# A change to a kernel

A Trainium2 kernel in raw Bass. Each change is traced through the code before it is run; then its result is given, and at the end why.

## The inputs

From the reference program:

~~~python
D_MODEL = 1024
BATCH = 1
SEQ = 1024
DEPTH = 1
N_MEM = 256
HEAD_DIM = 64
N_DIL_HEADS = 8
N_FOX_HEADS = 8
DIL_WIDTH = N_DIL_HEADS * HEAD_DIM
FOX_WIDTH = N_FOX_HEADS * HEAD_DIM
MIX_WIDTH = DIL_WIDTH + FOX_WIDTH
IN_WIDTH = 3 * DIL_WIDTH + 3 * FOX_WIDTH + N_FOX_HEADS
DIL_CONFIGS = ((128, 1), (512, 4), (2048, 16))
BLOCK = 128
N_XATTN_HEADS = 4
XATTN_HEAD_DIM = D_MODEL // N_XATTN_HEADS
D_FF = 4 * D_MODEL
EPS = 1e-6
NEG = -1e30
kernel_name = "hybrid_dilated_fox_block"
_drawn_inputs = setup_inputs
def setup_inputs(seed: int = 0) -> dict:
    key = jax.random.key(seed)
    ks = jax.random.split(key, 16)
    f32 = jnp.float32
    def w(k, shape):
        return jax.random.normal(k, shape, f32) * shape[0] ** -0.5
    def gain(k):
        return 1.0 + 0.05 * jax.random.normal(k, (D_MODEL,), f32)
    return {
        "x": jax.random.normal(ks[0], (BATCH, SEQ, D_MODEL), f32),
        "mem": jax.random.normal(ks[1], (BATCH, N_MEM, D_MODEL), f32),
        "g_mix": gain(ks[2]),
        "w_in": w(ks[3], (D_MODEL, IN_WIDTH)),
        "b_forget": 0.1 * jax.random.normal(ks[4], (N_FOX_HEADS,), f32),
        "w_out": w(ks[5], (MIX_WIDTH, D_MODEL)),
        "g_xattn": gain(ks[6]),
        "g_mem": gain(ks[7]),
        "w_xq": w(ks[8], (D_MODEL, N_XATTN_HEADS * XATTN_HEAD_DIM)),
        "w_xk": w(ks[9], (D_MODEL, N_XATTN_HEADS * XATTN_HEAD_DIM)),
        "w_xv": w(ks[10], (D_MODEL, N_XATTN_HEADS * XATTN_HEAD_DIM)),
        "w_xo": w(ks[11], (N_XATTN_HEADS * XATTN_HEAD_DIM, D_MODEL)),
        "g_mlp": gain(ks[12]),
        "w_up": w(ks[13], (D_MODEL, D_FF)),
        "w_down": w(ks[14], (D_FF, D_MODEL)),
        "g_final": gain(ks[15]),
    }
def setup_inputs(seed=0):
    import zlib
    import numpy as np
    out = dict(_drawn_inputs(seed))
    spreads = {}
    factors = {'b_forget': 2.707, 'g_xattn': 8.0, 'g_mem': 7.854, 'g_mlp': 6.335}
    for name, (base, spread) in spreads.items():
        noise = np.random.default_rng([zlib.crc32(name.encode()), seed]).standard_normal(out[name].shape)
        drawn = base * np.exp(spread * noise) if base else spread * noise
        out[name] = __import__('jax').numpy.asarray(drawn.astype(out[name].dtype))
    for name, factor in factors.items():
        out[name] = (out[name] * factor).astype(out[name].dtype)
    return out
~~~

## The kernel

This version passes the check below. Parts that the changes do not touch are left out, as marked.

~~~python
import math
from contextlib import ExitStack
import numpy as np
import concourse.bass as bass
from concourse import mybir
P = 128
T = 1024
D = 1024
KT = D // P
TT = T // P
HALF = 512
N_MEM = 256
MT = N_MEM // P
HEAD = 64
PAIRS = 8
STEPS = 16
# ... lines 17 to 24 left out
V_, Q_, K_, GATE_ = range(4)
PAIR_TILES = ((V_, 0), (V_, 1), (Q_, 0), (K_, 0), (Q_, 1), (K_, 1))
FIRST_TILES = ((V_, 0), (Q_, 0), (K_, 0), (GATE_, 0), (GATE_, 1), (V_, 1), (Q_, 1), (K_, 1))
PRODUCTS = 3 * KT
KEY_BLOCKS = (1, 2, 3, 8, 1, 8, 2, 7, 4, 7, 3, 6, 4, 6, 5, 5)
STEP = tuple((KEY_BLOCKS[:u].count(n), n - 1) for u, n in enumerate(KEY_BLOCKS))
S_BLOCKS = 11
def gaps():
    room = []
    for u in range(STEPS):
        n, n1 = KEY_BLOCKS[u], KEY_BLOCKS[(u + 1) % STEPS]
        first = 1.0 + 0.15 * n
        room += [first, max(0.2, 2.3 + 0.18 * n1 - 0.07 * n - first)]
    return room
def pair_steps(has_next):
    room = gaps()
    total = PRODUCTS * len(PAIR_TILES) if has_next else 0
    order = []
    done = early = 0
    complete = None
    for u in range(STEPS):
        if u + 1 < STEPS or has_next:
            order.append(("QK", u + 1))
        order.append(("T", u))
        if u in VT_STEPS and has_next:
            order.append(("VT", VT_STEPS.index(u)))
        if u == 0:
            order.append(("last", len(PAIR_TILES) - 1))
        if complete is not None:
            order.append(("tile", complete))
            complete = None
        for part in range(2):
            upto = round(total * sum(room[:2 * u + part + 1]) / sum(room))
            while done < upto:
                j, r0 = divmod(done, PRODUCTS)
                r1 = min(PRODUCTS, r0 + upto - done)
                order.append(("G", j, r0, r1))
                if r1 == PRODUCTS:
                    complete = j
                done += r1 - r0
            if not has_next:
                if u in Y_STEPS:
                    order.append(("Y", 2 * Y_STEPS.index(u) + part))
                elif u > Y_STEPS[-1] and part == 0:
                    upto = round(EARLY_PRODUCTS * (u - Y_STEPS[-1]) / (STEPS - 1 - Y_STEPS[-1]))
                    while early < upto:
                        t, r0 = divmod(early, Y_PRODUCTS)
# ... lines 72 to 79 stand in the diff
           ("T", 2), ("O", 0, 0), ("N", 4), ("S", 5),
           ("T", 3), ("O", 0, 1), ("N", 5), ("S", 6),
           ("T", 4), ("O", 1, 0), ("N", 6), ("S", 7),
           ("T", 5), ("O", 1, 1), ("N", 7),
           ("T", 6), ("O", 2, 0), ("T", 7), ("O", 2, 1), ("O", 3, 0), ("O", 3, 1)]
Q_LAST = ((0, 0), (1, 0), (0, 1), (1, 1))
Y_STEPS = (1, 2, 3, 4, 5, 6, 7, 8)
Y_PRODUCTS = 3 * (PAIRS - 1)
EARLY_PRODUCTS = 2 * Y_PRODUCTS - 4
VT_STEPS = (8, 10)
def hybrid_layer(nc, x, mem, g_mix, w_in, b_forget, w_out, g_xattn, g_mem, w_xq, w_xk, w_xv, w_xo,
                 g_mlp, w_up, w_down, g_final, ident_c, masks_c, bias_c, out):
    f32, f32r = mybir.dt.float32, mybir.dt.float32r
    ALU, ACT, AX = mybir.AluOpType, mybir.ActivationFunctionType, mybir.AxisListType
    x_t = x[0].rearrange("(t p) d -> t p d", p=P)
    out_t = out[0].rearrange("(t p) d -> t p d", p=P)
    mem_t = mem[0].rearrange("(t p) d -> t p d", p=P)
    def k_rows(w):
        return w.rearrange("(k p) n -> p k n", p=P)
    w_in_k, w_out_k, w_xq_k, w_xk_k, w_xv_k, w_xo_k, w_up_k = map(
        k_rows, (w_in, w_out, w_xq, w_xk, w_xv, w_xo, w_up))
    op_rows = nc.dram_tensor("op_rows", (D_FF // 256, 7, 2, P, HALF), f32).ap()
    bias_rows = nc.dram_tensor("bias_rows", (2 * PAIRS, 8, T), f32).ap()
    base = 16 * KB + 448
    def at(name, shape, dt, kb):
        return nc.alloc_sbuf_tensor_at(name, shape, dt, offset=base + int(kb * KB))
    act_hi = at("act_hi", [P, KT, T], f32r, 0)
    act_lo = at("act_lo", [P, KT, T], f32r, 32)
    X = at("X", [P, TT, D], f32, 64)
    ident = at("ident", [P, P], f32, 96)
    row_max = at("row_max", [P, 2], f32, 96.5)
    row_sum = at("row_sum", [P, 2], f32, 96.5625)
    sum_sq = at("sum_sq", [P, 2], f32, 96.625)
    var = at("var", [P, 2], f32, 96.6875)
    std = at("std", [P, 2], f32, 96.75)
    rstd0 = at("rstd0", [P, 2], f32, 96.8125)
    newt = at("newt", [P, 2, 2], f32, 96.875)
    rstd = at("rstd", [P, 2], f32, 96.9375)
    x_max = at("x_max", [P, 3, X_HEADS], f32, 97)
    x_neg = at("x_neg", [P, 3, X_HEADS], f32, 97.0625)
    x_sum = at("x_sum", [P, 3, X_HEADS], f32, 97.125)
    x_inv = at("x_inv", [P, 3, X_HEADS], f32, 97.1875)
    b_col = at("b_col", [8, 1], f32, 97.25)
    row_inv = at("row_inv", [P, 2], f32, 97.3125)
    slot_kb = [98, 106, 114, 134, 142, 150, 158, 166]
    w_hi = [at(f"w_hi{i}", [P, 1024], f32r, kb) for i, kb in enumerate(slot_kb)]
    w_lo = [at(f"w_lo{i}", [P, 1024], f32r, kb + 4) for i, kb in enumerate(slot_kb)]
    raw = [at(f"raw{i}", [P, 1024], f32, 122 + 4 * i) for i in range(2)]
    sets = [[134 + 32 * a + 16 * h for h in range(2)] for a in range(2)]
    qhl = [[at(f"qhl{a}{h}", [P, T], f32r, sets[a][h]) for h in range(2)] for a in range(2)]
    khh = [[at(f"khh{a}{h}", [P, T], f32r, sets[a][h] + 4) for h in range(2)] for a in range(2)]
    qb_ = [[at(f"qb{a}{h}", [HEAD + 4, T], f32r, sets[a][h] + 8) for h in range(2)] for a in range(2)]
    klb = [[at(f"klb{a}{h}", [HEAD + 4, T], f32r, sets[a][h] + 12) for h in range(2)] for a in range(2)]
# ... lines 133 to 139 stand in the diff
    raw_first = [at(f"raw_first{i}", [P, 1024], f32, 198 + 4 * i) for i in range(2)]
    gate_raw = at("gate_raw", [P, 1024], f32, 178)
    gate_hi = at("gate_hi", [P, 1024], f32r, 182)
    gate_lo = at("gate_lo", [P, 1024], f32r, 186)
    gate_z = at("gate_z", [8, T], f32, 190)
    gate_e = at("gate_e", [8, T], f32, 194)
    cum = at("cum", [8, T], f32, 202)
    cum_hi = at("cum_hi", [8, T], f32r, 166)
    cum_lo = at("cum_lo", [8, T], f32r, 170)
    a_hn = [at(f"a_hn{i}", [P, D], f32, 166 + 4 * i) for i in range(2)]
    a_gain = at("a_gain", [P, D], f32, 174)
    c_hn = [at(f"c_hn{i}", [P, D], f32, 174 + 4 * i) for i in range(2)]
    c_gain = at("c_gain", [P, D], f32, 182)
    x_hn = [at(f"x_hn{i}", [P, D], f32, kb) for i, kb in enumerate((186, 202))]
    x_gain = at("x_gain", [P, D], f32, 198)
    m_gain = at("m_gain", [P, D], f32, 186)
    m_in = at("m_in", [P, D], f32, 130)
    mT_hi = at("mT_hi", [P, KT, N_MEM], f32r, 190)
    mT_lo = at("mT_lo", [P, KT, N_MEM], f32r, 198)
    kx = at("kx", [P, KT, N_MEM], f32, 150)
    vx = at("vx", [P, MT, D], f32, 98)
    vxT = at("vxT", [P, 2, N_MEM], f32, 130)
    qx = at("qx", [P, KT, T], f32, 158)
    Sx = [at(f"Sx{i}", [P, X_HEADS, N_MEM], f32, kb) for i, kb in enumerate((106, 110, 130))]
    pTx = [at(f"pTx{i}", [P, 2 * X_HEADS, 2 * P], f32, 190 + 8 * i) for i in range(2)]
    a_sq = [at(f"a_sq{j}", [P, HALF], f32, 98 + 2 * j) for j in range(4)]
    a_sum = [at(f"a_sum{j}", [P, HALF], f32, 150 + 2 * j) for j in range(4)]
    a_hi = [at(f"a_hi{i}", [P, HALF], f32r, 158 + 4 * i) for i in range(7)]
    a_lo = [at(f"a_lo{i}", [P, HALF], f32r, 160 + 4 * i) for i in range(7)]
    early, late = slice(0, HALF), slice(HALF, T)
    def quarter_at(name, dt, kb):
        return at(name, [P, 4, HALF], dt, kb)[:]
    act_late = at("act_late", [P, KT, T], f32, 32)
    B11, B21 = quarter_at("qB11", f32, 186), quarter_at("qB21", f32, 122)
    B12, B22 = act_late[:, 0:4, late], act_late[:, 4:8, late]
    SB, shared = quarter_at("qSB", f32, 98), quarter_at("shared", f32, 194)
    opA = [(act_hi[:, 0:4, early], act_hi[:, 4:8, early]), (act_lo[:, 0:4, early], act_lo[:, 4:8, early]),
           (act_hi[:, 0:4, late], act_hi[:, 4:8, late])]
    opB = [(quarter_at(f"opB{i}_hi", f32r, kb), quarter_at(f"opB{i}_lo", f32r, kb + 8)) for i, kb in enumerate((134, 106))]
    f_hn = [at(f"f_hn{i}", [P, D], f32, 150 + 4 * i) for i in range(4)]
    f_gain = at("f_gain", [P, D], f32, 130)
    f_sq = at("f_sq", [P, D], f32, 166)
    with ExitStack() as ctx:
        def sem(name):
            return ctx.enter_context(nc.semaphore(name))
        psS = [ctx.enter_context(nc.psum_tensor(f"psS{i}", [P, 1024], f32)) for i in range(2)]
        psG = [ctx.enter_context(nc.psum_tensor(f"psG{i}", [P, HALF], f32)) for i in range(2)]
        psO = ctx.enter_context(nc.psum_tensor("psO", [P, 2, HALF], f32))
        psX = [psS[0][:], psS[1][:], psO[:].rearrange("p a n -> p (a n)")]
# ... lines 189 to 219 left out
        max_done = sem("max_done")
        exp_done = sem("exp_done")
        inv_done = sem("inv_done")
        tr_done = sem("tr_done")
        pT_done = sem("pT_done")
        pv_done = sem("pv_done")
        o_out = sem("o_out")
# ... lines 227 to 263 left out
        def S_of(u):
            n = KEY_BLOCKS[u % STEPS]
# ... lines 266 to 269 left out
        SPLIT_AT = {("T", 2): 1, ("PV", 6): 2, ("PV", 13): 3}
# ... lines 271 to 279 left out
        LAST_COL = (PAIRS - 1) * P
# ... lines 281 to 304 left out
        DOWN_GROUPS = D_FF // T
# ... lines 306 to 310 left out
        def sums_count(g, name):
            order = ("T1", "T2", "T3", "T4") if g == DOWN_GROUPS - 1 else ("T1", "T2", "T4", "T3")
            return 4 * g + order.index(name) + 1
# ... lines 314 to 316 left out
        def part_bank(n, s):
            low = (psS[0][:, 0:HALF], psS[0][:, HALF:T], psS[1][:, 0:HALF], psS[1][:, HALF:T])
            high = (psG[0][:], psG[1][:], psO[:, 0, :], psO[:, 1, :])
# ... lines 320 to 322 left out
        def y_part(e):
            if e < 2 * TT:
                t, part = divmod(e, 2)
                n = 4 - part
                return psG[part][:, 0:n * P].rearrange("p (k t) -> p k t", t=P), slice(4 * part, 4 * part + n), slice(t * P, (t + 1) * P)
            i = e - 2 * TT
            return psS[i][:, 0:HALF], PAIRS - 1, slice(i * HALF, (i + 1) * HALF)
# ... lines 330 to 334 left out
        def _(sp):
# ... lines 336 to 343 left out
            def bias(heads, par):
                for h, head in enumerate(heads):
                    for side, dst in ((0, qb_), (1, klb)):
                        rows4 = bias_rows[bass.ds(head, 1), 4 * side:4 * side + 4, :].rearrange("o r n -> (o r) n")
                        sp.dma_start(dst[par][h][HEAD:HEAD + 4, :].bitcast(f32), rows4).then_inc(bias_loaded[par], 16)
# ... lines 349 to 368 left out
            for i in range(2):
                cols_i = slice(MASK_COL + i * P, MASK_COL + (i + 1) * P)
# ... lines 371 to 399 left out
            def out_block(m):
                if m == 4:
                    sp.wait_ge(pv_done, PAIRS * STEPS)
# ... lines 403 to 440 left out
            def op_load(n):
                g, kind = part_kind(n)
                i = OPS.index(DOWN[kind][0])
                sp.wait_ge(op_stored[i], 32 * 4 * (g + 1))
                for part in range(2):
                    src = op_rows[4 * g:4 * g + 4, i, part, :, :].rearrange("k p n -> p k n")
                    sp.dma_start(opA[n % 3][part].bitcast(f32), src).then_inc(op_loaded[n % 3], 16)
# ... lines 448 to 462 left out
            for n in range(N_PARTS - 3):
# ... lines 464 to 466 left out
                if g + 1 < DOWN_GROUPS:
# ... lines 468 to 471 left out
                    elif pos == 3:
# ... lines 473 to 476 left out
                    elif pos == 4:
# ... lines 478 to 485 left out
        def _(pool):
            with pool.Fori(0, QUADS) as q:
                for i in range(7):
                    pool.wait_ge(a_lo_done, q * 7 + (i + 1))
                    for part, src in enumerate((a_hi[i], a_lo[i])):
                        dst = op_rows[bass.ds(q, 1), i, part, :, :].rearrange("o p n -> (o p) n")
                        pool.dma_start(dst, src[:].bitcast(f32)).then_inc(op_stored[i], 16)
        @block.tensor
        def _(pe):
            def split_products(dst, parts, last_inc=None):
                n = len(parts)
                for k, (sh, sl, mh, ml) in enumerate(parts):
                    nc.tensor.matmul(dst, sh, mh, start=(k == 0), stop=False)
                    nc.tensor.matmul(dst, sh, ml, start=False, stop=False)
                    mm = nc.tensor.matmul(dst, sl, mh, start=False, stop=(k == n - 1))
                return mm
            def col_block(slot_hi, slot_lo, k):
                return slot_hi[:, k * P:(k + 1) * P], slot_lo[:, k * P:(k + 1) * P]
            def proj(j, chunk, half, r0, r1, slots):
                for r in range(r0, r1):
                    k, part = divmod(r, 3)
# ... lines 507 to 509 left out
                    a, b = ((hi, mh), (hi, ml), (lo, mh))[part]
                    mm = nc.tensor.matmul(psG[j % 2][:], a, b, start=(r == 0), stop=(r == 23))
                    if r == 23:
                        mm.then_inc(tile_done, 1)
            def scores(par, h, qb, u):
                n = (qb + 1) * P
                rows_q = slice(qb * P, (qb + 1) * P)
                for c in range(0, n, HALF):
                    dst = psS[u % 2][:, c:min(n, c + HALF)]
                    keys = slice(c, min(n, c + HALF))
                    nc.tensor.matmul(dst, qhl[par][h][:, rows_q], khh[par][h][:, keys], start=True, stop=False)
                    mm = nc.tensor.matmul(dst, qb_[par][h][:, rows_q], klb[par][h][:, keys], start=False, stop=True)
                mm.then_inc(qk_done, 1)
            def v_transposes(i, region):
                for b in range(4):
                    c = (4 * i + b) * P
                    mm = nc.tensor.transpose(psS[region][:, HALF + b * P:HALF + (b + 1) * P], vT[:, c:c + P], ident[:])
                mm.then_inc(vt_done, 1)
            def norm_tr(n, src):
# ... lines 529 to 531 left out
                for k in range(KT):
                    mm = nc.tensor.transpose(psS[n % 2][:, k * P:(k + 1) * P], src[:, k * P:(k + 1) * P], ident[:])
                mm.then_inc(n_tr, 1)
# ... lines 535 to 537 left out
            def first_tile(part):
                tok = slice(part * 256, (part + 1) * 256)
                mm = split_products(psG[0][:, tok], [(*col_block(w_hi[0], w_lo[0], k), act_hi[:, k, tok], act_lo[:, k, tok]) for k in range(KT)])
                if part:
                    mm.then_inc(tile_done, 1)
# ... lines 543 to 570 left out
            def out_product(t, r):
                k, part = divmod(r, 3)
                tok, cs = slice(t * P, (t + 1) * P), slice((k % 2) * HALF, (k % 2 + 1) * HALF)
                hi, lo = w_hi[OUT_SLOTS[k // 2]][:, cs], w_lo[OUT_SLOTS[k // 2]][:, cs]
                a, b = ((act_hi, hi), (act_hi, lo), (act_lo, hi))[part]
# ... lines 576 to 583 left out
            def pair_pe(p, par, has_next):
                for ev in pair_steps(has_next):
                    kind, u = ev[0], ev[1]
                    h, qb = STEP[u % STEPS]
                    if kind == "T":
                        pe.wait_ge(exp_done, p * 16 + (u + 1))
                        for b in range(qb + 1):
                            mm = nc.tensor.transpose(psS[u % 2][:, b * P:(b + 1) * P], S_of(u)[:, b * P:(b + 1) * P], ident[:])
                        mm.then_inc(tr_done, 1)
                    elif kind == "QK":
                        if u >= 2:
                            pe.wait_ge(pT_done, p * 16 + (u - 1))
                        if u == STEPS:
                            pe.wait_ge(tile_out, body_tile(p, 3))
                            pe.wait_ge(bias_loaded[1 - par], bias_count(p, par))
                            scores(1 - par, 0, 0, u)
                        else:
                            if u == 3:
                                pe.wait_ge(tile_out, body_tile(p, -1))
                                pe.wait_ge(vt_out, p * 2 + 2)
                            elif u == 14 and has_next:
                                pe.wait_ge(vt_out, p * 2 + 4)
                            scores(par, h, qb, u)
                    elif kind == "Y":
                        t, part = divmod(u, 2)
                        if u == 0:
                            pe.wait_ge(o_out, p * 16)
                            pe.wait_ge(tile_out, body_tile(p, -1))
                        if u >= 2:
                            pe.wait_ge(y_lo, u - 1)
                        for b in range(4 - part):
                            k = 4 * part + b
                            mm = nc.tensor.transpose(psG[part][:, b * P:(b + 1) * P], X[:, t, k * P:(k + 1) * P], ident[:])
                        mm.then_inc(yt_done, 1)
                    elif kind == "P":
                        early_products(*ev[1:])
                    elif kind == "VT":
                        if u == 0:
                            pe.wait_ge(tile_out, body_tile(p, 1))
                        else:
                            pe.wait_ge(vt_out, p * 2 + 3)
                        v_transposes(u, 0)
                    elif kind == "G":
                        j, r0, r1 = ev[1:]
                        chunk, half = PAIR_TILES[j]
                        if r0 == 0:
                            pe.wait_ge(tile_out, body_tile(p, j - 2))
                            if half == 0:
                                pe.wait_ge(lo_done, p * 3 + (3 + chunk + 1))
                        slot = pair_slot(par, chunk)
                        proj(j, 0, half, r0, r1, [(w_hi[slot], w_lo[slot])])
                    elif kind == "PV":
                        if u == 0:
                            pe.wait_ge(vt_out, p * 2 + 2)
                        pe.wait_ge(pT_done, p * 16 + (u + 1))
# ... lines 639 to 645 stand in the diff
                if isinstance(p, int):
                    return 64 * ((p + 1) // 2 + 1)
                return (p + (2 + par)) * 32
            with pe.Fori(0, 3) as it:
                for par in range(2):
                    pair_pe(it * 2 + par, par, True)
            pair_pe(6, 0, True)
            pair_pe(7, 1, False)
            def token_tile(psum, t, slots4):
                parts = []
                for k in range(KT):
                    i = slots4[k // 2]
                    cs = slice((k % 2) * HALF, (k % 2 + 1) * HALF)
                    tok = slice(t * P, (t + 1) * P)
                    parts.append((act_hi[:, k, tok], act_lo[:, k, tok], w_hi[i][:, cs], w_lo[i][:, cs]))
                return split_products(psum[:], parts)
            def residual_product(g0, block0, w_slots, n0, hn, halves, before):
                for half in halves:
                    for t in range(TT):
                        g = g0 + half * TT + t
                        before(half, t)
                        if t == 0:
                            pe.wait_ge(lo_done, B_BLOCKS + block0 + 4 * half + 4)
                        pe.wait_ge(tile_out, g - 1)
                        token_tile(psG[g % 2], t, w_slots[4 * half:4 * half + 4]).then_inc(tile_done, 1)
                        if half and t >= 2:
                            norm_tr(n0 + t - 2, hn[(n0 + t) % 2])
            def last_y_transposes(i):
                pe.wait_ge(o_out, PAIRS * STEPS - (3, 0)[i])
                pe.wait_ge(pT_done, PAIRS * STEPS - 1 + i)
                for b in range(4):
                    mm = nc.tensor.transpose(psS[i][:, b * P:(b + 1) * P], X[:, 4 * i + b, LAST_COL:D], ident[:])
                mm.then_inc(yt_done, 1)
            last_y_transposes(0)
            early_products(1, EARLY_PRODUCTS - Y_PRODUCTS, Y_PRODUCTS)
            last_y_transposes(1)
            for t in range(TT):
                if t == 0:
                    pe.wait_ge(y_lo, 2 * TT + 1)
                if t == TT // 2:
                    pe.wait_ge(y_lo, Y_PARTS)
                if t >= 2:
                    pe.wait_ge(tile_out, G_OUT + t - 1)
                for r in range(Y_PRODUCTS if t < 2 else 0, PRODUCTS):
                    mm = out_product(t, r)
                mm.then_inc(tile_done, 1)
            def before_out(half, t):
                if t == 1:
# ... lines 694 to 709 left out
            def xv_step(c, i, last):
# ... lines 711 to 716 left out
                for b in range(MT):
                    mm = nc.tensor.transpose(psO[:, i, b * P:(b + 1) * P], vxT[:, i, b * P:(b + 1) * P], ident[:])
                mm.then_inc(tile_done, 1)
# ... lines 720 to 728 left out
            def q_tile(i, half, bank):
                tok = slice(half * HALF, (half + 1) * HALF)
# ... lines 731 to 742 left out
            def x_scores(t):
# ... lines 744 to 749 left out
                for h in range(X_HEADS):
                    for c in range(2):
                        mm = nc.tensor.matmul(psX[t % 3][:, h * N_MEM:(h + 1) * N_MEM], qx[:, 2 * h + c, t * P:(t + 1) * P],
                                              kx[:, 2 * h + c, :], start=(c == 0), stop=(c == 1))
                mm.then_inc(sx_done, 1)
            def x_transposes(t):
                pe.wait_ge(sx_norm, t + 1)
                for b in range(2 * X_HEADS):
                    h, c = divmod(b, 2)
                    mm = nc.tensor.transpose(psX[t % 3][:, b * P:(b + 1) * P], Sx[t % 3][:, h, c * P:(c + 1) * P], ident[:])
                mm.then_inc(sx_tr, 1)
            def x_outputs(q, part):
                pe.wait_ge(sx_pT, 2 * q + 2)
                for h in (2 * part, 2 * part + 1):
                    g = G_PV + X_HEADS * q + h
                    pe.wait_ge(tile_out, g - 1)
                    for jj in range(2):
                        j = 2 * h + jj
                        for c in range(MT):
                            mm = nc.tensor.matmul(psG[g % 2][:, jj * 256:(jj + 1) * 256], vx[:, c, j * P:(j + 1) * P],
                                                  pTx[q % 2][:, 2 * h + c, :], start=(c == 0), stop=(c == MT - 1))
                    mm.then_inc(tile_done, 1)
            for ev in X_STEPS:
                if ev[0] == "S":
                    x_scores(ev[1])
                elif ev[0] == "T":
                    x_transposes(ev[1])
                elif ev[0] == "O":
                    x_outputs(*ev[1:])
                elif ev[0] == "Q":
# ... lines 780 to 782 left out
            def up_quad(q, par, first=False):
                for j in range(4):
# ... lines 785 to 794 left out
                    tok = slice(half * HALF, (half + 1) * HALF)
# ... lines 796 to 804 left out
            def down_part(n):
# ... lines 806 to 808 left out
                for s in range(4):
                    if n >= 2:
                        pe.wait_ge(part_out, 4 * (n - 2) + s + 1)
                    elif n == 1 and s < 2:
                        pe.wait_ge(up_out, 4 * QUADS)
                    tok = slice(s * P, (s + 1) * P)
                    for k in range(4):
                        for r, (a, b) in enumerate(((0, 0), (0, 1), (1, 0))):
                            mm = nc.tensor.matmul(part_bank(n, s), a_op[a][:, k, tok], b_op[b][:, k, :],
                                                  start=(k == 0 and r == 0), stop=(k == 3 and r == 2))
                    mm.then_inc(part_done, 1)
# ... lines 820 to 822 left out
        def _(act):
            def split_hi(dst, src, sem_, *waits):
                for s_, v in waits:
                    act.wait_ge(s_, v)
                nc.scalar.activation(dst, src, ACT.Copy).then_inc(sem_, 1)
            def sq(n, src, *waits, squares=psO[:].rearrange("p a n -> p (a n)")):
# ... lines 829 to 833 left out
            def root(n):
                i = slice(n % 2, n % 2 + 1)
                act.wait_ge(n_var, n + 1)
                nc.scalar.activation(std[:, i], var[:, i], ACT.Sqrt).then_inc(n_std, 1)
            def norm_hi(n, dst):
                act.wait_ge(n_tr, n + 1)
                nc.scalar.activation(dst, psS[n % 2][:].rearrange("p (k t) -> p k t", t=P), ACT.Copy).then_inc(n_hi, 1)
# ... lines 841 to 848 left out
                if t >= 2:
                    norm_hi(t - 2, act_tile(t - 2))
                if t == 3:
                    split_hi(w_hi[0][:], raw[0][:], hi_done, (rawB, 16))
                if t in (5, 6):
                    i = t - 5
                    split_hi((w_hi[1], first_k[0])[i][:], raw_first[i][:], hi_done, (raw_first_loaded[i], 16))
            split_hi(gate_hi[:], gate_raw[:], gate_hi_done, (gate_loaded, 16))
            def qk_hi_out(j, chunk, half, a):
                tok = slice(half * HALF, (half + 1) * HALF)
                for h in range(2):
                    src = psG[j % 2][h * HEAD:(h + 1) * HEAD, :]
                    places = (qhl[a][h][0:HEAD, tok], qb_[a][h][0:HEAD, tok]) if chunk == Q_ else \
                             (khh[a][h][0:HEAD, tok], khh[a][h][HEAD:P, tok])
                    for dst in places:
                        e = nc.scalar.activation(dst, src, ACT.Copy, scale=1.0 / math.sqrt(HEAD) if chunk == Q_ else 1.0)
                e.then_inc(qk_hi, 1)
            for j, (chunk, half) in enumerate(FIRST_TILES):
                if chunk in (Q_, K_) and j < PRO_TILES - 1:
                    act.wait_ge(tile_done, j + 1)
                    qk_hi_out(j, chunk, half, 0)
                if chunk == V_ and half == 1:
                    act.wait_ge(tile_out, 5)
                    nc.scalar.activation(gate_e[:], gate_z[:], ACT.Abs).then_inc(gate_act, 1)
                    act.wait_ge(gate_act, 1)
                    nc.scalar.activation(gate_e[:], gate_e[:], ACT.Exp, scale=-1.0).then_inc(gate_act, 1)
                    act.wait_ge(gate_act, 2)
                    nc.scalar.activation(gate_e[:], gate_e[:], ACT.Ln, bias=1.0).then_inc(gate_act, 1)
                if chunk == Q_ and half == 1:
                    split_hi(w_hi[1][:], raw[0][:], hi_done, (rawB, 32))
            def exp_step(u, value):
                act.wait_ge(max_done, value)
                nc.scalar.activation(S_of(u), S_of(u), ACT.Exp, bias=row_max[:, u % 2:u % 2 + 1], scale=-1.0,
                                     accum_out=row_sum[:, u % 2:u % 2 + 1]).then_inc(exp_done, 1)
            exp_step(0, 1)
            def block_hi(m, slot, value=None, i=None):
                if m is not None:
                    i, n = raw_of(m)
                    value = 16 * n
                act.wait_ge(rawC[i], value)
                nc.scalar.activation(w_hi[slot][:], raw[i][:], ACT.Copy).then_inc(hi_done, 1)
            def y_hi_out(e):
                act.wait_ge(yt_done, e + 1)
                src, k, tok = y_part(e)
                nc.scalar.activation(act_hi[:, k, tok], src, ACT.Copy).then_inc(y_hi, 1)
            def pair_act(p, par, has_next, splits):
                for ev in pair_steps(has_next):
                    kind, u = ev[0], ev[1]
# ... lines 897 to 903 stand in the diff
                            m = OUT_STEPS.index(u)
                            block_hi(C_OUT + m, OUT_SLOTS[m])
                    elif kind == "Y":
                        y_hi_out(u)
                    elif kind == "last":
                        act.wait_ge(tile_done, body_tile(p, -1))
                        qk_hi_out(LAST, *PAIR_TILES[LAST], par)
                    elif kind == "tile" and PAIR_TILES[u][0] != V_ and u != LAST:
                        act.wait_ge(cum_stored, 64)
                        act.wait_ge(tile_done, body_tile(p, u))
                        qk_hi_out(u, *PAIR_TILES[u], 1 - par)
                    ahead = SPLIT_AT.get((kind, u))
                    if ahead and has_next and (splits or ahead < 3):
                        act.wait_ge(tile_done, body_tile(p, {1: -1, 2: 1, 3: 4}[ahead]))
                        split_hi(w_hi[pair_slot(par, ahead)][:], raw[0][:], hi_done, (rawB, p * 48 + 16 * (ahead + 2)))
            with act.Fori(0, 3) as it:
                for par in range(2):
                    pair_act(it * 2 + par, par, True, True)
            pair_act(6, 0, True, False)
            pair_act(7, 1, False, False)
            for e in (2 * TT, 2 * TT + 1):
                y_hi_out(e)
            for m in range(4, 8):
                block_hi(C_OUT + m, OUT_SLOTS[m])
            sq(N_M, m_in[:], (m_loaded[0], 16))
            root(N_M)
            sq(N_M + 1, m_in[:], (m_loaded[1], 16))
            root(N_M + 1)
            for t in range(MT):
                norm_hi(N_M + t, mT_hi[:, :, t * P:(t + 1) * P])
            def residual_norm_act(g0, n0, extra, tiles=TT):
                for t in range(TT):
                    n = n0 + t
                    if t < tiles:
                        sq(n, X[:, t, :], (tile_out, g0 + TT + t + 1))
                        root(n)
                    if t >= 2:
                        norm_hi(n - 2, act_tile(t - 2))
                    extra(t)
            def last_norm_his(n0):
                for t in (TT - 2, TT - 1):
                    norm_hi(n0 + t, act_tile(t))
            def extra_c(t):
                if t in (2, 3):
                    block_hi(C_XK + t - 2, X_SLOTS[t - 2])
            residual_norm_act(G_OUT, N_C, extra_c, TT - 1)
            def xk_his(c):
                for i in range(2):
# ... lines 952 to 975 left out
            def x_pT(t):
# ... lines 977 to 981 left out
                nc.scalar.activation(pTx[q % 2][:, :, o:o + P], psX[t % 3].rearrange("p (b t) -> p b t", t=P), ACT.Copy).then_inc(sx_pT, 1)
            def x_out(q, part):
                for h in (2 * part, 2 * part + 1):
                    g = G_PV + X_HEADS * q + h
                    act.wait_ge(tile_done, g + 1)
                    nc.scalar.activation(act_hi[:, 2 * h:2 * h + 2, q * 256:(q + 1) * 256],
                                         psG[g % 2][:].rearrange("p (j t) -> p j t", j=2), ACT.Copy).then_inc(hi_out, 1)
            for ev in X_STEPS:
                if ev[0] == "S":
                    x_exp(ev[1])
                elif ev[0] == "T":
                    x_pT(ev[1])
                elif ev[0] == "O":
                    x_out(*ev[1:])
                elif ev[0] == "Q":
# ... lines 997 to 1009 left out
            def op_hi_out(n):
                g, kind = part_kind(n)
                name = DOWN[kind][1]
# ... lines 1013 to 1020 left out
                nc.scalar.activation(opB[n % 2][0], b_source(g, name), ACT.Copy).then_inc(op_hi, 1)
            def a_hi_out(q, name, first):
# ... lines 1023 to 1026 left out
                nc.scalar.activation(a_hi[i][:], a_tile(name)[:], ACT.Copy).then_inc(a_hi_done, 1)
# ... lines 1028 to 1054 left out
            for n in range(N_PARTS):
                if n + 1 < N_PARTS:
                    op_hi_out(n + 1)
                if n % 7 == 0:
                    g = n // 7
                    for s in range(4):
# ... lines 1061 to 1063 left out
                        nc.scalar.activation(shared[:, s, :], part_bank(n, s), ACT.Copy).then_inc(shared_set, 1)
# ... lines 1065 to 1069 left out
        def _(dve):
            def lo_part(dst, src, hi, sem_):
                nc.vector.tensor_tensor(dst, src, hi.bitcast(f32), ALU.subtract).then_inc(sem_, 1)
            def norm_var(n):
                i = slice(n % 2, n % 2 + 1)
                dve.wait_ge(n_sq, n + 1)
                nc.vector.tensor_scalar(var[:, i], sum_sq[:, i], 1.0 / D, EPS, ALU.mult, ALU.add).then_inc(n_var, 1)
            def norm_scale(n, src, dst, gain_t, *waits):
                i = slice(n % 2, n % 2 + 1)
# ... lines 1079 to 1090 left out
            def norm_lo(n, dst_lo, dst_hi):
                dve.wait_ge(n_hi, n + 1)
                lo_part(dst_lo, psS[n % 2][:].rearrange("p (k t) -> p k t", t=P), dst_hi, n_lo)
# ... lines 1094 to 1101 left out
            def tile_rest(j, chunk, half, a, hi_count):
                tok = slice(half * HALF, (half + 1) * HALF)
                if chunk == V_:
                    nc.vector.tensor_copy(vT[:, tok], psG[j % 2][:]).then_inc(tile_out, 1)
                else:
                    dve.wait_ge(qk_hi, hi_count)
                    for h in range(2):
                        src = psG[j % 2][h * HEAD:(h + 1) * HEAD, :]
                        if chunk == Q_:
                            e = nc.vector.scalar_tensor_tensor(qhl[a][h][HEAD:P, tok], src, 1.0 / math.sqrt(HEAD),
                                                               qhl[a][h][0:HEAD, tok].bitcast(f32), ALU.mult, ALU.subtract)
                        else:
                            e = nc.vector.tensor_tensor(klb[a][h][0:HEAD, tok], src, khh[a][h][0:HEAD, tok].bitcast(f32),
# ... lines 1115 to 1139 left out
            def v_out(i, a, region):
                nc.vector.tensor_copy(V[a][:, 4 * i:4 * i + 4, :],
                                      psS[region][:, HALF:2 * HALF].rearrange("p (b d) -> p b d", d=P)).then_inc(vt_out, 1)
# ... lines 1143 to 1149 left out
                if chunk == GATE_:
                    nc.vector.tensor_scalar(gate_z[:, half * HALF:(half + 1) * HALF], psG[j % 2][0:8, :], b_col[:], None,
                                            ALU.add).then_inc(tile_out, 1)
                else:
                    tile_rest(j, chunk, half, 0, {1: 1, 2: 2, 6: 3, 7: 4}.get(j))
                if j == 6:
                    block_lo(3, 1, raw[0])
                if j == 5:
                    dve.wait_ge(gate_act, 1)
                    nc.vector.tensor_scalar(gate_z[:], gate_z[:], -1.0, 0.0, ALU.mult, ALU.max).then_inc(gate_dve, 1)
                    dve.wait_ge(gate_dve, 1)
                    dve.wait_ge(gate_act, 3)
                    nc.vector.tensor_tensor(gate_z[:], gate_z[:], gate_e[:], ALU.add).then_inc(gate_dve, 1)
                    dve.wait_ge(gate_dve, 2)
                    nc.vector.tensor_tensor_scan(cum[:], gate_z[:], gate_z[:], 0.0, ALU.add, ALU.bypass).then_inc(gate_dve, 1)
                    dve.wait_ge(gate_dve, 3)
                    nc.vector.tensor_copy(cum_hi[:], cum[:]).then_inc(gate_dve, 1)
                    dve.wait_ge(gate_dve, 4)
                    nc.vector.tensor_tensor(cum_lo[:], cum[:], cum_hi[:].bitcast(f32), ALU.subtract).then_inc(gate_dve, 1)
                    dve.wait_ge(gate_dve, 5)
                    nc.vector.tensor_scalar(gate_z[:], cum_hi[:].bitcast(f32), -1.0, None, ALU.mult).then_inc(gate_dve, 1)
                    nc.vector.tensor_scalar(gate_e[:], cum_lo[:].bitcast(f32), -1.0, None, ALU.mult).then_inc(gate_dve, 1)
            def blocks(a):
                return a.rearrange("p (b k) -> p b k", k=P)
            def max_step(u, value, col):
                n = KEY_BLOCKS[u % STEPS]
                dve.wait_ge(qk_done, value)
                dve.sem_inc(max_gate, 1)
                rows = blocks(last_mask[:])[:, TT - n:TT, :] if col is None else X[:, TT - n:TT, col:col + P]
                nc.vector.tensor_tensor_reduce(out=blocks(S_of(u)), in0=blocks(psS[u % 2][:, 0:n * P]), in1=rows, scale=-1.0,
                                               scalar=3.0e38, op0=ALU.add, op1=ALU.min,
                                               accum_out=row_max[:, u % 2:u % 2 + 1]).then_inc(max_done, 1)
            for i in range(2):
                dve.wait_ge(vt_done, i + 1)
                v_out(i, 0, i)
            dve.wait_ge(mask_loaded, 32)
            max_step(0, 1, MASK_COL)
            def y_split(e):
                dve.wait_ge(y_hi, e + 1)
                src, k, tok = y_part(e)
                lo_part(act_lo[:, k, tok], src, act_hi[:, k, tok], y_lo)
            def mask_col(p):
                return MASK_COL + p // 4 * P
            def pair_dve(p, par, has_next, splits, col, next_col):
                if not has_next:
                    dve.wait_ge(last_mask_loaded, 16)
                for ev in pair_steps(has_next):
                    kind, u = ev[0], ev[1]
                    h, qb = STEP[u % STEPS]
                    if kind == "QK":
                        max_step(u, p * 16 + (u + 1), next_col if u == STEPS else col)
                    elif kind == "PV":
                        i = slice(u % 2, u % 2 + 1)
                        dve.wait_ge(exp_done, p * 16 + (u + 1))
                        nc.vector.reciprocal(row_inv[:, i], row_sum[:, i]).then_inc(inv_done, 1)
                        dve.wait_ge(inv_done, p * 16 + (u + 1))
                        dve.wait_ge(pv_done, p * 16 + (u + 1))
                        dst = X[:, qb, bass.ds(p * P + h * HEAD, HEAD)]
                        nc.vector.tensor_scalar(dst, psO[:, u % 2, 0:HEAD], row_inv[:, i], None,
                                                ALU.mult).then_inc(o_out, 1)
                    elif kind == "tile":
                        chunk, half = PAIR_TILES[u]
                        dve.wait_ge(tile_done, body_tile(p, u))
                        if chunk != V_:
                            dve.wait_ge(cum_stored, 64)
                        if u != LAST:
                            tile_rest(u, chunk, half, 1 - par, p * 4 + (4 + QK_COUNT.get(u, 0)))
                    elif kind == "Y":
                        y_split(u)
                    elif kind == "last":
                        dve.wait_ge(tile_done, body_tile(p, -1))
                        tile_rest(LAST, *PAIR_TILES[LAST], par, p * 4 + 4)
                    elif kind == "VT":
                        dve.wait_ge(vt_done, p * 2 + (u + 3))
                        v_out(u, 1 - par, 0)
                    elif kind == "T" and not has_next and u in OUT_STEPS:
                        m = OUT_STEPS.index(u)
                        later_lo(C_OUT + m, OUT_SLOTS[m])
                    ahead = SPLIT_AT.get((kind, u))
                    if ahead and has_next and (splits or ahead < 3):
                        block_lo(p * 3 + (3 + ahead), pair_slot(par, ahead), raw[0])
            for p in range(PAIRS - 1):
                pair_dve(p, p % 2, True, p < PAIRS - 2, mask_col(p), mask_col(min(p + 1, PAIRS - 2)))
            pair_dve(PAIRS - 1, 1, False, False, None, None)
            def add_residual(g, t, half):
                dve.wait_ge(tile_done, g + 1)
                cs = slice(half * HALF, (half + 1) * HALF)
                nc.vector.tensor_tensor(X[:, t, cs], X[:, t, cs], psG[g % 2][:], ALU.add).then_inc(tile_out, 1)
            for e in (2 * TT, 2 * TT + 1):
                y_split(e)
            for t in range(1, TT):
                dve.wait_ge(x_loaded[t - 1], 32)
                add_residual(G_OUT + t - 1, t - 1, 0)
                if t in (2, 3, 4, 5):
                    later_lo(C_OUT + 2 + t, OUT_SLOTS[2 + t])
                if t == 6:
                    norm_var(N_M)
                    norm_scale(N_M, m_in[:], c_hn[0], m_gain, (gain_loaded[2], 16))
            dve.wait_ge(x_loaded[TT - 1], 32)
            add_residual(G_OUT + TT - 1, TT - 1, 0)
            norm_var(N_M + 1)
            norm_scale(N_M + 1, m_in[:], c_hn[1], m_gain, (gain_loaded[2], 16))
            for t in range(MT):
                norm_lo(N_M + t, mT_lo[:, :, t * P:(t + 1) * P], mT_hi[:, :, t * P:(t + 1) * P])
            def residual_norm_dve(g0, n0, hn, gain_t, gain_sem, extra, tiles=TT):
# ... lines 1255 to 1286 left out
            def xv_out(c, i, last):
# ... lines 1288 to 1292 left out
                nc.vector.tensor_copy(vx[:, :, bass.ds(c * 256 + i * P, P)],
                                      psO[:, i, 0:N_MEM].rearrange("p (b d) -> p b d", d=P)).then_inc(tile_out, 1)
# ... lines 1295 to 1326 left out
            def x_out_lo(q, part):
                for h in (2 * part, 2 * part + 1):
                    g = G_PV + X_HEADS * q + h
                    dve.wait_ge(hi_out, X_HEADS * q + h + 1)
                    tok = slice(q * 256, (q + 1) * 256)
                    lo_part(act_lo[:, 2 * h:2 * h + 2, tok], psG[g % 2][:].rearrange("p (j t) -> p j t", j=2),
                            act_hi[:, 2 * h:2 * h + 2, tok], tile_out)
            for ev in X_STEPS:
                if ev[0] == "S":
                    x_row_max(ev[1])
                elif ev[0] == "N":
                    x_normalise(ev[1])
                elif ev[0] == "O":
                    x_out_lo(*ev[1:])
                elif ev[0] == "Q":
# ... lines 1342 to 1354 left out
            def op_lo_out(n):
                hi, lo = opB[n % 2]
                dve.wait_ge(op_hi, n + 1)
                g, kind = part_kind(n)
                nc.vector.tensor_tensor(lo, b_source(g, DOWN[kind][1]), hi.bitcast(f32), ALU.subtract).then_inc(op_done, 1)
            def sum_out(g, name):
# ... lines 1361 to 1369 left out
                elif name == "T2":
# ... lines 1371 to 1373 left out
                elif name == "T4":
# ... lines 1375 to 1482 left out
def kernel(**inputs):
# ... lines 1484 to 1487 left out
    for name in _INS:
        a = np.ascontiguousarray(inputs[name])
        arrays[f"in_{name}_dram"] = a
        args.append(nc.dram_tensor(f"in_{name}_dram", a.shape, mybir.dt.from_np(a.dtype), kind="ExternalInput").ap())
    for name, a in _shape_constants().items():
        arrays[f"const_{name}_dram"] = a
        args.append(nc.dram_tensor(f"const_{name}_dram", a.shape, mybir.dt.from_np(a.dtype), kind="ExternalInput").ap())
    args.append(nc.dram_tensor("out_0_dram", (1, T, D), mybir.dt.float32, kind="ExternalOutput").ap())
# ... lines 1496 to 1498 left out
~~~

## The check

Each version is built for the chip and then run in the instruction-level simulator with its race detector on. The run must end, and the outputs must be finite and agree with the reference within bounds. A version can fail by a data race, a semaphore race, a deadlock, NaN or inf, wrong values, a read of memory that it has not written, or a refusal by the build. The simulator fills memory that was never written with NaN and refuses most reads of bytes that still belong to an earlier tile. The race detector takes semaphore waits and drains, with what follows from them, as order. Queue order serves between TensorE's matmuls and transposes, except in the row-tile case below; on another engine it does not order a compute instruction's write after an earlier compute instruction's read, whatever the distance. It also counts as data races, when nothing orders them, two engines on one PSUM bank and 32-partition quadrant, reads included; two matmuls from different row tiles of one tiling mode into one bank and quadrant; and two Pool instructions in which different Q7 cores both read or both write the same 16 partitions, the cores being counted from each operand's start partition. A wait on an engine's compute instruction covers its earlier compute instructions. Most reads of SBUF or PSUM bytes last written under another tensor's name are refused, padding included.

## Change 1, to the kernel above

~~~diff
--- before.py
+++ after.py
@@ -72,8 +72,9 @@
                         r1 = min(Y_PRODUCTS, r0 + upto - early)
                         order.append(("P", t, r0, r1))
                         early += r1 - r0
-            if part == 0:
-                order.append(("PV", u))
+            if part == 0 and u:
+                order.append(("PV", u - 1))
+    order.append(("PV", STEPS - 1))
     return order
 X_STEPS = [("S", 0), ("S", 1), ("N", 0), ("S", 2), ("N", 1), ("Q",), ("N", 2),
            ("T", 0), ("T", 1), ("S", 3), ("S", 4), ("N", 3),
@@ -133,7 +134,7 @@
     V = [at(f"V{a}", [P, TT, P], f32, kb) for a, kb in enumerate((198, 118))]
     vT = at("vT", [P, T], f32, 114)
     S = at("S", [P, S_BLOCKS * P], f32, 202)
-    pT = at("pT", [P, T], f32, 126)
+    pT = [at(f"pT{i}", [P, T], f32, 126 + 4 * i) for i in range(2)]
     last_mask = at("last_mask", [P, T], f32, 98)
     MASK_COL = D - 2 * P
     first_k = (at("first_k_hi", [P, 1024], f32r, 118), at("first_k_lo", [P, 1024], f32r, 126))
@@ -639,7 +640,7 @@
                         if u >= 2:
                             pe.wait_ge(o_out, p * 16 + (u - 1))
                         for b in range(qb + 1):
-                            mm = nc.tensor.matmul(psO[:, u % 2, 0:HEAD], pT[:, b * P:(b + 1) * P],
+                            mm = nc.tensor.matmul(psO[:, u % 2, 0:HEAD], pT[u % 2][:, b * P:(b + 1) * P],
                                                   V[par][:, b, h * HEAD:(h + 1) * HEAD], start=(b == 0), stop=(b == qb))
                         mm.then_inc(pv_done, 1)
             def bias_count(p, par):
@@ -897,7 +898,7 @@
                     if kind == "T":
                         n = KEY_BLOCKS[u] * P
                         act.wait_ge(tr_done, p * 16 + (u + 1))
-                        nc.scalar.activation(pT[:, 0:n], psS[u % 2][:, 0:n], ACT.Copy).then_inc(pT_done, 1)
+                        nc.scalar.activation(pT[u % 2][:, 0:n], psS[u % 2][:, 0:n], ACT.Copy).then_inc(pT_done, 1)
                         if u + 1 < STEPS or has_next:
                             exp_step(u + 1, p * 16 + (u + 2))
                         if not has_next and u in OUT_STEPS:
~~~

### Trace

1. Hunks in order.
 - `pair_steps`: `("PV", u)` after part 0 becomes `("PV", u - 1)` from u=1, with `("PV", 15)` appended at the end. This list drives PE, ACT and DVE, so it touches pT, psO, V, row_sum, row_inv, pv_done, inv_done and o_out.
 - `pT` becomes two [P, 1024] f32 buffers at 126 and 130 KB.
 - The PV matmul reads `pT[u % 2]`.
 - The ACT copy writes `pT[u % 2]`.

2. New pT space. Each buffer is 4 KB: pT0 is 126–130 as before, pT1 is 130–134. `slot_kb` 134 and `sets` 134 start just above, and `V[1]` ends at 122. Sharing 130–134 are `m_in`, `vxT`, `Sx2` and `f_gain`. Is `m_in` loaded while pairs still use pT1? The load's wait is in left-out lines, so this stays undecided. ACT's reads of `m_in` come after all pairs.

3. pT reuse. Does copy u overwrite pT[u%2] before PV(u-2) has read it? PE order in step u-1 is QK(u), T(u-1), ..., PV(u-2); then T(u) in step u. ACT waits `tr_done, p * 16 + (u + 1)`, raised by T(u) on PE after PV(u-2), and a wait on a compute instruction covers that engine's earlier compute instructions. For u=2, PV(0) sits in step 1, before T(2). For u=0 of the next pair, PV(14) and PV(15) both precede T(0). That wait orders the reuse.

4. Waits for a cycle. PV(u) needs pT_done u+1 and o_out u-1. In step 1, PV(0) needs pT_done 1, given by the copy in ACT's T(0). PV(2) in step 3 needs o_out 1, given by DVE's PV(0) in step 1. QK(2) needs pT_done 1, issued without needing any PV. The end PV(15) needs o_out 14, from PV(13) in step 14. For the last pair, Y(0) waits o_out 112, already reached by the previous pair's PV(15), which is now last in its list and needs nothing from pair 7. No cycle appears in the printed waits.

5. V reuse. `v_out` writes V[1-par] at VT steps 8 and 10 of pair p; its last reader is PV(15) of pair p-1, on PE before the VT transposes of pair p, whose vt_done DVE awaits. Ordered.

6. row_sum. `exp_step(u)` writes `row_sum[:, u%2]` as `accum_out`; DVE reads it at PV(u): `nc.vector.reciprocal(row_inv[:, i], row_sum[:, i])`. What keeps exp(u+2) from overwriting the column before that read? Its only own wait is `max_done, value`.
 - Before: DVE issued PV(u) in step u, then max_step(u+2) at QK in step u+1, so max_done for u+2 covered the reciprocal.
 - After, p=0: DVE runs max 0 and max 1, then step 1: max 2, T1, ..., PV(0). ACT's T(1) waits tr_done 2, copies pT1, then exp_step(2, 3) waits max_done 3. That value is reached at max 2, before DVE's reciprocal(0).

7. Could another ACT wait close it? tr_done 2 comes from T(1), which waits exp_done 2 and follows QK(2), which waits pT_done 1. None follows reciprocal(0). inv_done is awaited only by DVE in the printed lines; o_out is awaited by PE, and PV(2), awaiting o_out 1, comes in step 3, after T(1). So ACT's write of column 0 by exp(2) and DVE's read of column 0 are unordered. A middle step, u=7: max 9 in step 8 precedes reciprocal(7), and exp(9) in ACT's T(8) needs only max_done for 9. The same holds each step through u=13, and across pairs where QK(16) exists: max of the next step 0 in step 15 precedes PV(14).

8. row_inv. Reciprocal(u) rewrites the column read by tensor_scalar(u-2). Formerly max_step(u) followed that read, and exp_done for u covered it. Now tensor_scalar(u-2) comes after max_step(u), so exp(u) no longer covers it. In-order issue on DVE does not order the write after the earlier read, and the skill's VectorE page says its pipeline flush is no data-visibility fence. PV(u-1) awaits only o_out u-2, one short of the needed u-1. A second exposed pair.

9. row_max. max_step(u+2) waits qk_done, whose QK waited pT_done u+1, after exp(u) on ACT; unaffected. psO bank u%2: PV(u) waits o_out u-1, covering the read of u-2.

10. Weighing. The row_sum conflict arises in pair 0 at steps 1–2, ahead of the row_inv one, on every schedule as a missing order. Wrong sums might follow if exp(2) wins, but the race detector should report first. The forecast is a data race on `row_sum` between ACT's exp(2) and DVE's reciprocal(0).

Verdict before the run: it fails with a data race (chance of passing: 3 in 100).

### Result

The version failed with a data race.

~~~text
RaceCondition: Single-core race (core 0)
WRITE(row_sum_54) without proper synchronization with prior op READ(row_sum_54) which is DVE instruction #91, but this WRITE is only synchronized with DVE instructions through #90.
Prior Instruction I-8085 : DVE Reciprocal wait:S[exp_done]>=1 out=[dt.float32@row_inv_66_set:[[2, 128], [1, 1]]] in=[dt.float32@row_sum_54_set:[[2, 128], [1, 1]]]  update:S[inv_done]++1
Current Instruction I-6673 : ACT Activation wait:S[max_done]>=R[Activation_tmp_6670] out=[dt.float32@S_104_set:[[1408, 128], [1, 384]], dt.float32@row_sum_54_set:[[2, 128], [1, 1]]] in=[dt.float32@S_104_set:[[1408, 128], [1, 384]], dt.float32@row_max_53_set:[[2, 128], [1, 1]], -1, 0] func=ActivationFunctionType.Exp  update:S[exp_done]++1
~~~

## Trying a fix

Steps 6 and 7 found this fault. The message's WRITE of `row_sum` is ACT's Exp, and its prior READ is DVE instruction #91, the Reciprocal that waits `exp_done` >= 1, so reciprocal(0). DVE is covered only through #90. More `row_sum` columns move the rewrite behind a later `max_done`.

~~~diff
--- before.py
+++ after.py
@@ -110,5 +110,5 @@
     ident = at("ident", [P, P], f32, 96)
     row_max = at("row_max", [P, 2], f32, 96.5)
-    row_sum = at("row_sum", [P, 2], f32, 96.5625)
+    row_sum = at("row_sum", [P, 4], f32, 96.5625)
     sum_sq = at("sum_sq", [P, 2], f32, 96.625)
     var = at("var", [P, 2], f32, 96.6875)
@@ -881,5 +881,5 @@
                 act.wait_ge(max_done, value)
                 nc.scalar.activation(S_of(u), S_of(u), ACT.Exp, bias=row_max[:, u % 2:u % 2 + 1], scale=-1.0,
-                                     accum_out=row_sum[:, u % 2:u % 2 + 1]).then_inc(exp_done, 1)
+                                     accum_out=row_sum[:, u % 4:u % 4 + 1]).then_inc(exp_done, 1)
             exp_step(0, 1)
             def block_hi(m, slot, value=None, i=None):
@@ -1203,5 +1203,5 @@
                         i = slice(u % 2, u % 2 + 1)
                         dve.wait_ge(exp_done, p * 16 + (u + 1))
-                        nc.vector.reciprocal(row_inv[:, i], row_sum[:, i]).then_inc(inv_done, 1)
+                        nc.vector.reciprocal(row_inv[:, i], row_sum[:, u % 4:u % 4 + 1]).then_inc(inv_done, 1)
                         dve.wait_ge(inv_done, p * 16 + (u + 1))
                         dve.wait_ge(pv_done, p * 16 + (u + 1))
~~~

Reciprocal(u) now precedes max(u+3) on DVE, whose `max_done` exp(u+3) awaits, so exp(u+4) may rewrite the column. Sixteen steps keep the columns aligned across pairs. Four floats fit in the 64 bytes before `sum_sq`. `row_inv` needs no more columns: before tensor_scalar(u-1), DVE waits for reciprocal(u-1), which covers tensor_scalar(u-2). The remaining risk is an early load of `m_in` over `pT1` in left-out lines; success is likelier. Chance of passing: 82 in 100.

The patched version passed the check.

The pass confirms that four `row_sum` columns cure the fault, and that `row_inv` may keep two in the check; the patched version was not run on a chip. The patch adds no wait and keeps both `pT` buffers and the later PV. It gives up only two more floats per partition. The run also lets `m_in` and `pT[1]` share 130–134 KB.

## Why change 1 failed

The deciding rule is the check's: semaphore waits and drains, with what follows from them, are order. The Trainium skill's architecture overview also says that engines run in parallel unless a semaphore stands between them. Before the change, the reciprocal of step u stood ahead of `max_step(u + 2)` in DVE's list, so the `max_done` that the next exp on that column awaited covered it.

`row_inv` was protected before and after the change by another rule of the check: a wait on an engine's compute instruction covers its earlier compute instructions. Before it scales step u-1, DVE waits `inv_done` for reciprocal(u-1), which it issued after scaling step u-2. Reciprocal(u) comes after that wait.

A chip would be harmed by the failing version: in pair 7, `y_split` waits `y_hi`, which ACT raises after `exp_step(u + 1)`, and the reciprocal of u-1 follows in DVE's list, so it reads the wrong sum (not run).

The trace in hindsight. The forecast was right. Step 6 decided it, and step 7 rightly found no other wait that closes it.

Step 8's conclusion, "A second exposed pair", is false. It looked at `max_step` and `o_out` but not at DVE's own `inv_done` wait, which orders the rewrite of `row_inv` after the scaling of step u-2. The patched version passed with two `row_inv` columns and no new wait.

Step 10's "might follow if exp(2) wins" fits the reciprocal of step 0 in pair 0; the trace did not see that `y_hi` in pair 7 makes the overwrite certain.

Step 2 left `m_in` against `pT[1]` open because the load's wait is left out; the pass of the patched version, which keeps both buffers, settles that for the check.

To carry over. When a consumer is moved one step later in an event list shared by several engines, recheck every buffer it reads or rewrites, not only the one that was doubled: here `pT` got its second slot, but `row_sum` had relied on the consumer standing before a later `max_step`. Then look for every wait that may still order a pair, an engine's wait on its own semaphore included: `inv_done` kept `row_inv` safe.
